# A change to a kernel

A Trainium2 kernel in raw Bass. Each change is traced through the code before it is run; then its result is given, and at the end why.

## The inputs

From the reference program:

~~~python
D_MODEL = 1024
BATCH = 1
SEQ = 1024
DEPTH = 1
DEC_BATCH = 1
DEC_SEQ = 64
PAST_LEN = 2048
CHUNK = 64
Q_BLOCK = 128
MIX_WIDTH = D_MODEL
DIFF_WIDTH = MIX_WIDTH // 2
SB_WIDTH = MIX_WIDTH - DIFF_WIDTH
DIFF_HEADS = 4
DIFF_QK_DIM = 64
DIFF_V_DIM = DIFF_WIDTH // DIFF_HEADS
DIFF_QK_WIDTH = DIFF_HEADS * 2 * DIFF_QK_DIM
SB_HEADS = 8
SB_HEAD_DIM = SB_WIDTH // SB_HEADS
IN_WIDTH = 2 * DIFF_QK_WIDTH + DIFF_WIDTH + 3 * SB_WIDTH
D_FF = -(-8 * D_MODEL // (3 * 256)) * 256
RMS_EPS = 1e-6
NEG_INF = -1e30
kernel_name = 'hymba_diff_stickbreak_stream_step'
_drawn_inputs = setup_inputs
def setup_inputs(seed: int = 0) -> dict:
    key = jax.random.key(seed)
    ks = jax.random.split(key, 20)
    f32 = jnp.float32
    nrm = lambda k, shape, scale: jax.random.normal(k, shape, f32) * scale
    return {
        'x_prompt': nrm(ks[0], (BATCH, SEQ, D_MODEL), 1.0),
        'x_sample': nrm(ks[1], (DEC_BATCH, DEC_SEQ, D_MODEL), 1.0),
        'cache_diff_k': nrm(ks[2], (DEPTH, DEC_BATCH, PAST_LEN, DIFF_HEADS, 2 * DIFF_QK_DIM), 1.0),
        'cache_diff_v': nrm(ks[3], (DEPTH, DEC_BATCH, PAST_LEN, DIFF_HEADS, DIFF_V_DIM), 1.0),
        'cache_sb_k': nrm(ks[4], (DEPTH, DEC_BATCH, PAST_LEN, SB_HEADS, SB_HEAD_DIM), 1.0),
        'cache_sb_v': nrm(ks[5], (DEPTH, DEC_BATCH, PAST_LEN, SB_HEADS, SB_HEAD_DIM), 1.0),
        'norm_attn_g': 1.0 + nrm(ks[6], (DEPTH, D_MODEL), 0.02),
        'w_in': nrm(ks[7], (DEPTH, D_MODEL, IN_WIDTH), D_MODEL ** -0.5),
        'lambda_q1': nrm(ks[8], (DEPTH, DIFF_QK_DIM), 0.1),
        'lambda_k1': nrm(ks[9], (DEPTH, DIFF_QK_DIM), 0.1),
        'lambda_q2': nrm(ks[10], (DEPTH, DIFF_QK_DIM), 0.1),
        'lambda_k2': nrm(ks[11], (DEPTH, DIFF_QK_DIM), 0.1),
        'diff_subln_g': 1.0 + nrm(ks[12], (DEPTH, DIFF_V_DIM), 0.02),
        'w_out': nrm(ks[13], (DEPTH, MIX_WIDTH, D_MODEL), MIX_WIDTH ** -0.5),
        'norm_ffn_g': 1.0 + nrm(ks[14], (DEPTH, D_MODEL), 0.02),
        'w_gate': nrm(ks[15], (DEPTH, D_MODEL, D_FF), D_MODEL ** -0.5),
        'w_up': nrm(ks[16], (DEPTH, D_MODEL, D_FF), D_MODEL ** -0.5),
        'w_down': nrm(ks[17], (DEPTH, D_FF, D_MODEL), D_FF ** -0.5),
        'norm_final_g': 1.0 + nrm(ks[18], (D_MODEL,), 0.02),
    }
def setup_inputs(seed=0):
    import zlib
    import numpy as np
    out = dict(_drawn_inputs(seed))
    spreads = {}
    factors = {'norm_attn_g': 2.734,
     'lambda_k1': 8.0,
     'lambda_q2': 8.0,
     'diff_subln_g': 6.046,
     'norm_ffn_g': 4.566,
     'norm_final_g': 8.402,
     'cache_diff_k': 8.0,
     'cache_diff_v': 8.0}
    for name, (base, spread) in spreads.items():
        noise = np.random.default_rng([zlib.crc32(name.encode()), seed]).standard_normal(out[name].shape)
        drawn = base * np.exp(spread * noise) if base else spread * noise
        out[name] = __import__('jax').numpy.asarray(drawn.astype(out[name].dtype))
    for name, factor in factors.items():
        out[name] = (out[name] * factor).astype(out[name].dtype)
    return out
~~~

## The kernel

This version passes the check below. Parts that the changes do not touch are left out, as marked.

~~~python
import itertools
import math
from contextlib import ExitStack
import concourse.bass as bass
from concourse import mybir
F32 = mybir.dt.float32
F32R = mybir.dt.float32r
ALU = mybir.AluOpType
ACT = mybir.ActivationFunctionType
AX = mybir.AxisListType
P = 128
CHUNK = 64
# ... lines 13 to 15 left out
BANK = 512
# ... lines 17 to 19 left out
    t0, n = tiles[i]
    return prompt[t0:t0 + n, :] if i < len(tiles) - 1 else sample[0:n, :]
def norm_rows_act(nc, act, src, junk, sumsq, done, count):
    if count:
        act.wait_ge(done, count)
    nc.scalar.activation(junk, src, ACT.Square, accum_out=sumsq).then_inc(done, 1)
# ... lines 26 to 30 left out
    tiles = token_tiles(t["seq"], t["dec"])
    dec = t["dec"]
    NT, T = len(tiles), t["seq"] + dec
    D = t["x_prompt"].shape[1]
    KD = D // P
    NG = t["w_in"].shape[1] // BANK
    w_in = t["w_in"].rearrange("(k p) n -> p k n", p=P)
    with ExitStack() as ctx:
        def sbuf(name, shape, dtype=F32):
            return ctx.enter_context(nc.sbuf_tensor(name, shape, dtype))
        def psum(name, shape):
            return ctx.enter_context(nc.psum_tensor(name, shape, F32))
        def sem(name):
            return ctx.enter_context(nc.semaphore(name))
        x_sb = sbuf("x_sb", [P, 3, D])
        xn = sbuf("xn", [P, 2, D])
        squares = sbuf("squares", [P, D])
        g_sb = sbuf("g_sb", [P, D])
        sumsq = sbuf("sumsq", [P, NT])
# ... lines 50 to 54 left out
        w_hi, w_lo = ([t["shared"][:, (2 * b + a) * KD * BANK:(2 * b + a + 1) * KD * BANK]
                       .rearrange("p (k n) -> p k n", k=KD) for b in range(2)] for a in range(2))
# ... lines 57 to 62 left out
        g_loaded = sem("g_loaded")
        squared = sem("squared")
        rstd_done = sem("rstd_done")
# ... lines 66 to 68 left out
        n_lo = sem("n_lo")
        w_hi_done = sem("w_hi_done")
        w_lo_done = sem("w_lo_done")
# ... lines 72 to 74 left out
        summed = sem("summed")
# ... lines 76 to 133 left out
            def square(i):
                n = tiles[i][1]
                act.wait_ge(x_loaded[i % 3], 16 * (i // 3 + 1))
                norm_rows_act(nc, act, x_sb[0:n, i % 3], squares[0:n], sumsq[0:n, i:i + 1], squared, i)
# ... lines 138 to 282 left out
    t0, n = token_tiles(t["seq"], t["dec"])[i]
    half = t["mixed1"].shape[1]
    landed = t["m_loaded"][i % 2]
# ... lines 286 to 291 left out
    seq, dec, past = t["seq"], t["dec"], t["past"]
    NU, ND, SPU = 8, 4, 5
# ... lines 294 to 374 left out
        for kind, table in (("prep", prep_at), ("shift", shift_at), ("wout", wout_at)):
# ... lines 376 to 397 left out
    raw_landed = []
    for e, (kind, piece) in enumerate(raw_list):
        raw_landed.append((raw_landed[e - RAW] if e >= RAW else 0) + 16 * raw_loads(kind, piece))
    with ExitStack() as ctx:
        def sbuf(name, shape, dtype=F32):
            return ctx.enter_context(nc.sbuf_tensor(name, shape, dtype))
        def psum(name, shape):
            return ctx.enter_context(nc.psum_tensor(name, shape, F32))
        def sem(name):
            return ctx.enter_context(nc.semaphore(name))
# ... lines 408 to 420 left out
        raw = t["staging"][:].rearrange("p (s i n) -> p s i n", s=RAW, n=P)
# ... lines 422 to 436 left out
        raw_loaded = t["raw_loaded"]
# ... lines 438 to 1010 left out
def mix(nc, t):
    tiles = token_tiles(t["seq"], t["dec"])
    NT = len(tiles)
    D = t["x_prompt"].shape[1]
# ... lines 1015 to 1020 left out
    with ExitStack() as ctx:
        def sbuf(name, shape, dtype=F32):
            return ctx.enter_context(nc.sbuf_tensor(name, shape, dtype))
        def psum(name, shape):
            return ctx.enter_context(nc.psum_tensor(name, shape, F32))
        def sem(name):
            return ctx.enter_context(nc.semaphore(name))
# ... lines 1028 to 1036 left out
        g_sb = sbuf("g3", [P, D])
        sumsq = sbuf("sumsq3", [P, NT])
# ... lines 1039 to 1046 left out
        h_loaded = [sem(f"h_loaded{i}") for i in range(NT)]
        g_loaded = sem("g_loaded3")
# ... lines 1049 to 1056 left out
        multiplied = sem("multiplied")
        h_added = sem("h_added")
        lows_added = sem("lows_added")
        squared = sem("squared3")
        rstd_done = sem("rstd_done3")
# ... lines 1062 to 1065 left out
        n_hi, n_lo, sums = t["n_hi"], t["n_lo"], t["sums"]
# ... lines 1067 to 1071 left out
            def load_h(j):
                m = tiles[j][1]
                if j >= 3:
                    sp.wait_ge(h_stored[j % 3], 16 * (j // 3))
                    sp.wait_ge(normed, j - 2)
                sp.dma_start(h_ring[0:m, j % 3], split_rows(tiles, t["x_prompt"], t["x_sample"], j)) \
                    .then_inc(h_loaded[j], 16)
# ... lines 1079 to 1100 left out
            def row_norm(i):
                n = tiles[i][1]
                pool.wait_ge(squared, i + 1)
                rstd_pool(nc, pool, ms[0:n, i:i + 1], sumsq[0:n, i:i + 1], rstd[0:n, i:i + 1],
                          t["neg_half"][0:n, 0:1], D, rstd_done, i)
# ... lines 1106 to 1229 left out
        def _(pe):
# ... lines 1231 to 1250 left out
            for i in range(NT):
# ... lines 1252 to 1255 left out
                for j in range(2):
# ... lines 1257 to 1259 left out
                    for k in range(KD):
# ... lines 1261 to 1271 left out
                        b_hi, b_lo = (x[:, k, j * BANK:(j + 1) * BANK] for x in (wo_hi, wo_lo))
                        nc.tensor.matmul(out, mT_hi[:, i % 2, k, 0:n], b_hi, start=(k == 0), stop=False)
                        nc.tensor.matmul(out, mT_hi[:, i % 2, k, 0:n], b_lo, start=False, stop=False)
                        last = nc.tensor.matmul(out, mT_lo[:, i % 2, k, 0:n], b_hi, start=False, stop=(k == KD - 1))
# ... lines 1276 to 1285 left out
def feed(nc, t):
    seq, dec = t["seq"], t["dec"]
    tiles = token_tiles(seq, dec)
    NT, T = len(tiles), seq + dec
    D = t["x_prompt"].shape[1]
    KD = D // P
    HK = KD // 2
    TH = t["half"]
    near = seq - TH
    CW = TH // 2
    WIDTH = HK * TH
    NF = t["w_gate"].shape[1] // P
    NU = NF
# ... lines 1299 to 1307 stand in the diff
        def psum(name, shape):
            return ctx.enter_context(nc.psum_tensor(name, shape, F32))
        def sem(name):
            return ctx.enter_context(nc.semaphore(name))
        staging, shared, blocks, raw_n, spare = t["staging"], t["shared"], t["blocks"], t["raw_n"], t["spare"]
        part_late = sbuf("part_late", [P, 2 * WIDTH], F32R)
        areas = t["areas"] + [part_late[:]]
        part_hi, part_lo = ([x[:, s * WIDTH:(s + 1) * WIDTH].rearrange("p (k n) -> p k n", k=HK) for x in areas]
# ... lines 1316 to 1323 left out
        aux = sbuf("aux", [P, TH + HK * P])
        first = aux[:, 0:TH]
        s4 = aux[:, TH:].rearrange("p (k n) -> p k n", n=P)
        s1, s2 = (staging[:, 2 * D + a * HK * P:2 * D + (a + 1) * HK * P].rearrange("p (k n) -> p k n", k=HK)
                  for a in range(2))
        pair_raw = t["pair_raw"]
# ... lines 1330 to 1354 stand in the diff
        n_hi, n_lo, sums = t["n_hi"], t["n_lo"], t["sums"]
        pair_loaded = t["pair_loaded"]
        w_sums = sem("w_sums")
        w_hi_done = sem("w_hi_done4")
        w_lo_done = sem("w_lo_done4")
        multiplied = sem("multiplied4")
# ... lines 1361 to 1366 left out
        c22_done = sem("c22_done")
        c21_done = sem("c21_done")
# ... lines 1369 to 1385 stand in the diff
        y_stored = sem("y_stored")
        block = ctx.enter_context(nc.Block())
# ... lines 1388 to 1390 left out
        def product_source(m):
            u, s = divmod(m, NPROD)
            a11, a12, a21, a22 = raw_parts(u)
            return ((a11, 0), (a12, 0), (s2, 2), (s1, 1), (a21, 3), (a22, 0), (s4, 4))[s]
        def done(u, s):
            return NPROD * u + s + 1
        @block.sync
        def _(sp):
            def load(u):
                if u == 1:
                    sp.wait_ge(n_lo, 3)
                    sp.wait_ge(sums, 6)
                elif u >= 2:
# ... lines 1404 to 1471 stand in the diff
            for m in range(M):
                pool.wait_ge(w_hi_done, m + 1)
# ... lines 1474 to 1493 stand in the diff
                u, s = divmod(m, NPROD)
                src, needs = product_source(m)
# ... lines 1496 to 1504 left out
            def split_n(k):
                src = (spare, raw_n[0][0], raw_n[0][1], raw_n[1][0], raw_n[1][1])[k - 2]
                if k < 6:
                    act.wait_ge(sums, (4, 3, 5, 6)[k - 2])
                nc.scalar.copy(part_hi[k], src).then_inc(n_hi, 1)
            def keep_first(u):
                if u >= 1:
                    act.wait_ge(p16_done, u)
                act.wait_ge(multiplied, done(u, 0))
                nc.scalar.copy(two(first), bank(u, 0)).then_inc(first_done, 1)
# ... lines 1515 to 1530 stand in the diff
            split_w(2)
            split_n(3)
            split_w(3)
            for n in range(M):
                u, s = divmod(n, NPROD)
# ... lines 1536 to 1538 left out
                    split_n(4 + s)
                if n + RING - 2 < M:
# ... lines 1541 to 1553 stand in the diff
                rest = slice(near, TH)
                b11, b12, b21, b22 = raw_n[0][0], raw_n[0][1], raw_n[1][0], raw_n[1][1]
                if k == 0:
                    nc.vector.tensor_tensor(b11[:, :, rest], b12[:, :, rest], b11[:, :, rest],
                                            ALU.subtract).then_inc(sums, 1)
                elif k == 1:
                    dve.wait_ge(sums, 3)
                    nc.vector.tensor_tensor(spare[:, :, rest], b22[:, :, rest], b11[:, :, rest],
                                            ALU.subtract).then_inc(sums, 1)
# ... lines 1563 to 1569 left out
            def split_n(k):
                src = (spare, raw_n[0][0], raw_n[0][1], raw_n[1][0], raw_n[1][1])[k - 2]
                dve.wait_ge(n_hi, k + 1)
                nc.vector.tensor_tensor(part_lo[k], src, part_hi[k].bitcast(F32), ALU.subtract).then_inc(n_lo, 1)
            def sum_w(u, k):
                a11, a12, a21, a22 = raw_parts(u)
# ... lines 1576 to 1583 left out
                dst, x, y, op = ((s1, a21, a22, ALU.add), (s2, s1, a11, ALU.subtract),
# ... lines 1585 to 1588 left out
            def sum_12(u):
                dve.wait_ge(multiplied, done(u, 1))
                dve.wait_ge(first_done, u + 1)
                if u == 0:
                    dve.wait_ge(n_lo, 4)
                if u == 1:
                    dve.wait_ge(n_lo, 5)
                if u % 2 == 0 and u >= 2:
                    dve.wait_ge(hidden_done, u // 2)
                if u % 2 == 1 and u >= 3:
                    dve.wait_ge(hidden_stored, 16 * (u // 2))
                nc.vector.tensor_tensor(two(out(u)[:, 0]), bank(u, 1), two(first), ALU.add).then_inc(c11_done, 1)
            def sum_16(u):
                dve.wait_ge(multiplied, done(u, 2))
                nc.vector.tensor_tensor(two(out(u)[:, 1]), bank(u, 2), two(first), ALU.add).then_inc(p16_done, 1)
            def sum_167(u):
                dve.wait_ge(multiplied, done(u, 4))
                dve.wait_ge(p16_done, u + 1)
                nc.vector.tensor_tensor(two(out(u)[:, 2]), bank(u, 4), two(out(u)[:, 1]),
                                        ALU.add).then_inc(p167_done, 1)
            def sum_165(u):
                c12 = two(out(u)[:, 1])
                nc.vector.tensor_tensor(c12, bank(u, 3), c12, ALU.add).then_inc(p165_done, 1)
# ... lines 1612 to 1615 left out
            def sum_1674(u):
                dve.wait_ge(multiplied, done(u, 5))
                c21 = two(out(u)[:, 2])
                nc.vector.tensor_tensor(c21, bank(u, 5), c21, ALU.add).then_inc(c21_done, 1)
            def sum_1653(u):
                dve.wait_ge(multiplied, done(u, 6))
                dve.wait_ge(p165_done, u + 1)
                c12 = two(out(u)[:, 1])
                nc.vector.tensor_tensor(c12, bank(u, 6), c12, ALU.add).then_inc(c12_done, 1)
            def hidden_values(u):
# ... lines 1626 to 1646 stand in the diff
            sum_n(1)
            sum_w(0, 0)
# ... lines 1649 to 1654 left out
            for u in range(NU):
# ... lines 1656 to 1659 left out
                    sum_w(0, 3)
                    split_n(5)
# ... lines 1662 to 1667 stand in the diff
                if u == 0:
                    split_n(6)
                    sum_w(1, 0)
                    sum_w(1, 1)
                if u + 1 < NU:
                    sum_w(u + 1, 2)
                sum_1674(u)
                if u + 1 < NU:
                    sum_w(u + 1, 3)
# ... lines 1677 to 1690 stand in the diff
            def product(u, s):
                m = NPROD * u + s
                if m >= 4:
                    old, r = divmod(m - 4, NPROD)
                    read = (first_done, c11_done, p16_done, c22_done, p167_done, c21_done, c12_done)[r]
                    pe.wait_ge(read, old + 1)
                if u == 0:
                    pe.wait_ge(n_lo, s + 1)
                pe.wait_ge(w_lo_done, m + 1)
                w_hi, w_lo = ring[m % RING]
                for c in range(2):
                    cols = slice(c * CW, (c + 1) * CW)
                    res = bank(u, s)[:, c]
                    for k in range(HK):
                        x_hi, x_lo = part_hi[s][:, k, cols], part_lo[s][:, k, cols]
                        nc.tensor.matmul(res, w_hi[:, k], x_hi, start=(k == 0), stop=False)
# ... lines 1707 to 1758 stand in the diff
    T = t["seq"] + t["dec"]
    with (
        nc.sbuf_tensor("ident", [P, P], F32) as ident,
        nc.sbuf_tensor("neg_half", [P, 4], F32) as neg_half,
        nc.sbuf_tensor("lam", [P, 8], F32) as lam,
        nc.semaphore("lam_dve") as lam_dve,
        nc.sbuf_tensor("staging", [P, 3 * D], F32) as staging,
        nc.sbuf_tensor("shared", [P, 2 * D * D // P], F32R) as shared,
        nc.semaphore("m_loaded0") as m_loaded0,
        nc.semaphore("m_loaded1") as m_loaded1,
# ... lines 1769 to 1771 left out
        nc.semaphore("parts_split_lo") as n_lo,
        nc.semaphore("part_sums") as sums,
        ExitStack() as ctx,
    ):
        stored = [ctx.enter_context(nc.semaphore(f"stored{i}")) for i in range(4)]
        raw_loaded = [ctx.enter_context(nc.semaphore(f"raw_loaded{i}")) for i in range(6)]
# ... lines 1778 to 1781 left out
        t["md"] = staging[:, 0:D].rearrange("p (s n) -> p s n", s=2)
        t["ms_raw"] = staging[:, D:2 * D].rearrange("p (s k n) -> p s k n", s=2, n=P)
        t["m1"] = staging[0:t["dec"], 2 * D:2 * D + half]
        t["squares_m"] = staging[:, 2 * D + half:3 * D]
        t["mixedT"] = nc.dram_tensor("mixedT", (half, T), F32, kind="Internal").ap()
        t["m_loaded"] = [m_loaded0, m_loaded1]
        t["pair_loaded"] = [pair_loaded0, pair_loaded1]
# ... lines 1789 to 1795 stand in the diff
        t["stored_all"] = [16 * len(range(s, outputs, 4)) for s in range(4)]
        t["raw_order"] = [4, 5] + sorted(range(4), key=lambda s: (s - outputs) % 4)
        t["wo_hi"], t["wo_lo"] = (shared[:, a:a + D * D // P].rearrange("p (k n) -> p k n", n=D)
                                  for a in (0, D * D // P))
        with nc.semaphore("cleared") as cleared, nc.Block() as block:
# ... lines 1801 to 1811 left out
        WIDTH = HK * TH
        with (
            nc.sbuf_tensor("blocks", [P, 5 * WIDTH], F32) as blocks,
            nc.sbuf_tensor("parts_early", [P, 6 * WIDTH], F32R) as parts_early,
        ):
# ... lines 1817 to 1820 left out
            areas = [parts_early[:, i * 2 * WIDTH:(i + 1) * 2 * WIDTH] for i in range(3)]
# ... lines 1822 to 1840 left out
    seq, dec, past, D = xp.shape[1], xs.shape[1], ck.shape[2], xp.shape[2]
# ... lines 1842 to 1855 left out
        rows = seq if "prompt" in name else dec
        shape = out_shapes.get(name, (rows, half))
# ... lines 1858 to 1865 left out
        for kind in "kv":
# ... lines 1867 to 1883 left out
~~~

## The check

Each version is built for the chip and then run in the instruction-level simulator with its race detector on. The run must end, and the outputs must be finite and agree with the reference within bounds. A version can fail by a data race, a semaphore race, a deadlock, NaN or inf, wrong values, a read of memory that it has not written, or a refusal by the build. The simulator fills memory that was never written with NaN and refuses most reads of bytes that still belong to an earlier tile. The race detector takes semaphore waits and drains, with what follows from them, as order. Queue order serves between TensorE's matmuls and transposes, except in the row-tile case below; on another engine it does not order a compute instruction's write after an earlier compute instruction's read, whatever the distance. It also counts as data races, when nothing orders them, two engines on one PSUM bank and 32-partition quadrant, reads included; two matmuls from different row tiles of one tiling mode into one bank and quadrant; and two Pool instructions in which different Q7 cores both read or both write the same 16 partitions, the cores being counted from each operand's start partition. A wait on an engine's compute instruction covers its earlier compute instructions. Most reads of SBUF or PSUM bytes last written under another tensor's name are refused, padding included.

## Change 1, to the kernel above

~~~diff
--- before.py
+++ after.py
@@ -1299,9 +1299,33 @@
     NPROD = 7
     M = NPROD * NU
     RING = 6
-    G = NF // 2
-    NY = 2 * NT
     AREAS = 7
+    NP = NF // 2
+    HT = seq // 2
+    TT = HT // P
+    GROUPS = [range(k, min(k + 4, NP)) for k in range(0, NP, 4)]
+    NG = len(GROUPS)
+    SLOTS, RAWS, NBANK = 12, 4, 6
+    EXTRA = NPROD
+    entries = []
+    for q in range(NPROD):
+        for ks in GROUPS:
+            entries += [(q, k) for k in ks]
+            if q == 0:
+                entries += [(EXTRA, k) for k in ks]
+    NE = len(entries)
+    TAKEN_BY = (("y11", "y12", "y21", "y22"), ("y11",), ("y12",), ("y12", "y21", "y22"), ("y12", "y22"),
+                ("y21", "y22"), ("y21",))
+    entry_of = {what: e for e, what in enumerate(entries)}
+    a_count = list(itertools.accumulate(int(q != EXTRA) for q, _ in entries))
+    def steps_until(q, k):
+        return ((q % NPROD) * NG + k // 4 + 1) * TT
+    def summed(name, q, r):
+        return TT * sum(name in names for names in TAKEN_BY[:q]) + r + 1
+    def step_of(q, r):
+        return (q * NG + NG - 1) * TT + r + 1
+    def last_group(q):
+        return entry_of[q, GROUPS[-1][0]]
     with ExitStack() as ctx:
         def sbuf(name, shape, dtype=F32):
             return ctx.enter_context(nc.sbuf_tensor(name, shape, dtype))
@@ -1330,25 +1354,37 @@
         gate = blocks[:, 3 * WIDTH:3 * WIDTH + 4 * TH].rearrange("p (b n) -> p b n", n=TH)
         hidden = blocks[:, 4 * WIDTH:4 * WIDTH + 4 * TH].rearrange("p (b n) -> p b n", n=TH)
         ps = psum("ps_up", [P, 4, 2, BANK])
-        ps_y = ps[:].rearrange("p a b n -> p (a b) n")
         def bank(u, s):
             return ps[:, (NPROD * u + s) % 4, :, 0:CW]
         def two(x):
             return x.rearrange("p (c n) -> p c n", c=2)
+        s_sums = blocks[:, 0:4 * HT].rearrange("p (b n) -> p b n", n=HT)
+        t_sums = blocks[:, WIDTH:WIDTH + 2 * D].rearrange("p (f n) -> p f n", f=2)
+        even, odd = (blocks[:, 4 * WIDTH + f * T:4 * WIDTH + (f + 1) * T] for f in range(2))
         h_all = blocks[:, 0:NT * D].rearrange("p (i n) -> p i n", n=D)
-        squares, g_sb = staging[:, 2 * D:3 * D], staging[:, D:2 * D]
-        def hT_place(f):
-            return 1 if f and f % 2 == 0 else 0
-        def hT_count(f):
-            return f // 2 if hT_place(f) else (f + 3) // 2
-        def hT_raw(f):
-            return blocks[:, NT * D:NT * D + T] if hT_place(f) else staging[:, 0:T]
-        def wd_raw(f):
-            return aux[:, 0:D] if f % 2 else staging[:, 2 * D:3 * D]
-        def area(f):
-            x = areas[f % AREAS]
-            hi, lo, w_hi, w_lo = itertools.accumulate((0, T + dec, T - dec, D))
-            return x[:, hi:hi + T + dec], x[:, lo:lo + T - dec], x[:, w_hi:w_hi + D], x[:, w_lo:w_lo + D]
+        ps_y = ps[:].rearrange("p a b n -> p (a b) n")
+        sample_raw = blocks[:, NT * D:NT * D + NF * dec].rearrange("p (f n) -> p f n", n=dec)
+        sample = part_late[:, 0:2 * NF * dec].rearrange("p (f n) -> p f n", n=2 * dec)
+        g_sb = sbuf("g4", [P, D])
+        squares = ps_y[:, 2:4].rearrange("p a n -> p (a n)")
+        raw_landed = []
+        for e, (q, k) in enumerate(entries):
+            raw_landed.append((raw_landed[e - RAWS] if e >= RAWS else 0) + (16 if q == EXTRA else 32))
+        norm_order = list(range(TT)) + [NT - 1] + list(range(TT, NT - 1))
+        def norm_entry(i):
+            return last_group(4) + 6 + norm_order.index(i)
+        def raw(e):
+            s = e % RAWS
+            x = staging[:, s * D:(s + 1) * D] if s < 3 else aux[:, 0:D]
+            return x[:, 0:HT], x[:, HT:]
+        def slot(e):
+            s = e % SLOTS
+            x = areas[s // 2][:, s % 2 * WIDTH:]
+            return [x[:, j * BANK:(j + 1) * BANK] for j in range(4)]
+        def result(n):
+            return ps_y[:, (4 + n % NBANK) % 8]
+        def sample_result(j):
+            return ps_y[:, 2 + j]
         sumsq = sbuf("sumsq4", [P, NT])
         ms = sbuf("ms4", [P, NT])
         rstd = sbuf("rstd4", [P, NT])
@@ -1369,17 +1405,26 @@
         c12_done = sem("c12_done")
         hidden_done = sem("hidden_done")
         hidden_stored = sem("hidden_stored")
-        hT_loaded = [sem(f"hT_loaded{i}") for i in range(2)]
-        wd_loaded = [sem(f"wd_loaded{i}") for i in range(2)]
-        f_hi = sem("f_hi")
-        h_lo = sem("h_lo")
-        h_lo_s = sem("h_lo_s")
-        wd_lo_done = sem("wd_lo_done")
+        wd_loaded = sem("wd_loaded")
+        t_made = sem("t_made")
+        t_stored = sem("t_stored")
+        s_made = sem("s_made")
+        s_stored = sem("s_stored")
+        raw_loaded = [sem(f"raw_loaded4{i}") for i in range(RAWS)]
+        a_hi_done = sem("a_hi_done")
+        a_lo_done = sem("a_lo_done")
+        b_hi_done = sem("b_hi_done")
+        b_lo_done = sem("b_lo_done")
+        sample_loaded = sem("sample_loaded")
+        sample_hi_done = sem("sample_hi_done")
+        sample_lo_done = sem("sample_lo_done")
+        sample_done = sem("sample_done")
+        sample_low = sem("sample_low")
+        sample_added = sem("sample_added")
+        step_done = sem("step_done")
+        corners = {name: sem(f"{name}_summed") for name in ("y11", "y12", "y21", "y22")}
         h_loaded = [sem(f"h_back{i}") for i in range(NT)]
         g_loaded = sem("g_loaded4")
-        y_done = sem("y_done")
-        y_added = sem("y_added")
-        lows_added = sem("lows_added4")
         squared = sem("squared4")
         rstd_done = sem("rstd_done4")
         y_normed = sem("y_normed")
@@ -1404,68 +1449,99 @@
                     sp.wait_ge(w_lo_done, NPROD * (u - 2) + 6)
                     sp.wait_ge(w_sums, 4 * (u - 1))
                 load_pair(t, sp, u, pair_raw[u % 2])
+            def load_weights(p):
+                sp.wait_ge(n_lo, AREAS)
+                if p:
+                    sp.wait_ge(t_stored, 16 * p)
+                src = t["w_down"].rearrange("(f p) n -> p f n", p=P)[:, 2 * p:2 * p + 2]
+                sp.dma_start(t_sums, src).then_inc(wd_loaded, 16)
+            def store_t(p):
+                sp.wait_ge(t_made, 4 * (p + 1))
+                sp.dma_start(t["t_dram"][p], t_sums).then_inc(t_stored, 16)
             def store_hidden(p):
                 sp.wait_ge(hidden_done, p + 1)
-                dst = t["hT_dram"].rearrange("(f p) n -> p f n", p=P)[:, 2 * p:2 * p + 2]
-                sp.dma_start(dst, hidden.rearrange("p (f b) n -> p f (b n)", f=2)).then_inc(hidden_stored, 16)
-            def load_f(f):
-                if f == 0:
+                dst = t["s_dram"][:, p].rearrange("j p n -> p j n")
+                both = hidden.rearrange("p (f b) n -> p f (b n)", f=2)
+                sp.dma_start(dst[:, 0:2], both[:, :, 0:HT]).then_inc(hidden_stored, 16)
+                sp.dma_start(dst[:, 6], odd[:, HT:seq]).then_inc(hidden_stored, 16)
+                sp.dma_start(t["sample_dram"][:, 2 * p:2 * p + 2], both[:, :, seq:T]).then_inc(hidden_stored, 16)
+            def store_s(p):
+                sp.wait_ge(s_made, 4 * (p + 1))
+                dst = t["s_dram"][:, p].rearrange("j p n -> p j n")
+                sp.dma_start(dst[:, 2:6], s_sums).then_inc(s_stored, 16)
+            def load_entry(e):
+                q, k = entries[e]
+                if e < 2:
                     sp.wait_ge(w_lo_done, NPROD * (NU - 2) + 6)
                     sp.wait_ge(w_sums, 4 * (NU - 1))
-                if f == 1:
-                    sp.wait_ge(h_lo, f)
-                    sp.wait_ge(h_lo_s, f)
-                if f == 2:
-                    sp.wait_ge(hidden_stored, 16 * (NU // 2))
-                if f >= 3:
-                    sp.wait_ge(h_lo, f - 1)
-                    sp.wait_ge(h_lo_s, f - 1)
-                sp.wait_ge(hidden_stored, 16 * (f // 2 + 1))
-                sp.dma_start(hT_raw(f), t["hT_dram"][f * P:(f + 1) * P, :]).then_inc(hT_loaded[hT_place(f)], 16)
-                if f == 0:
+                elif e == 2:
                     sp.wait_ge(w_lo_done, NPROD * (NU - 1) + 4)
                     sp.wait_ge(w_sums, 4 * NU)
-                if f == 1:
+                elif e == 3:
+                    sp.wait_ge(w_lo_done, M)
                     sp.wait_ge(p16_done, NU)
-                if f >= 2:
-                    sp.wait_ge(wd_lo_done, f - 1)
-                sp.dma_start(wd_raw(f), t["w_down"][f * P:(f + 1) * P, :]).then_inc(wd_loaded[f % 2], 16)
+                else:
+                    sp.wait_ge(a_lo_done, a_count[e - RAWS])
+                    sp.wait_ge(b_lo_done, e - RAWS + 1)
+                a_raw, b_raw = raw(e)
+                landed = raw_loaded[e % RAWS]
+                if q != EXTRA:
+                    sp.wait_ge(hidden_stored, 48 * (k + 1))
+                    sp.wait_ge(s_stored, 16 * (k + 1))
+                    sp.dma_start(a_raw, t["s_dram"][q, k]).then_inc(landed, 16)
+                rows = [t["w_down"][f * P:(f + 1) * P] for f in (2 * k, 2 * k + 1)]
+                t_even, t_odd = t["t_dram"][k, :, 0], t["t_dram"][k, :, 1]
+                left, right = slice(0, HT), slice(HT, D)
+                if 3 <= q < NPROD:
+                    sp.wait_ge(t_stored, 16 * (k + 1))
+                src = (rows[0][:, left], rows[1][:, left], rows[1][:, right], t_odd[:, right], t_even[:, left],
+                       t_even[:, right], t_odd[:, left], rows[0][:, right])[q]
+                sp.dma_start(b_raw, src).then_inc(landed, 16)
             def load_h(i):
                 t0, n = tiles[i]
                 if i == 0:
-                    sp.wait_ge(n_lo, AREAS)
+                    sp.wait_ge(s_stored, 16 * NP)
+                if i == 2:
+                    sp.wait_ge(t_stored, 16 * NP)
                 if i == 4:
                     sp.wait_ge(w_lo_done, M)
                 if i == 6:
                     sp.wait_ge(hidden_done, NU // 2)
                 if i == 8:
-                    sp.wait_ge(hidden_stored, 16 * (NU // 2))
+                    sp.wait_ge(hidden_stored, 48 * NP)
                 sp.wait_ge(t["h_stored"][i % 3], 16 * (i // 3 + 1))
                 sp.dma_start(h_all[0:n, i], t["h_dram"][t0:t0 + n, :]).then_inc(h_loaded[i], 16)
-            load(1)
-            for p in range(NU // 2):
-                for u in (2 * p + 2, 2 * p + 3):
-                    if u < NU:
-                        load(u)
-                if p == NU // 2 - 1:
-                    for i in range(4):
-                        load_h(i)
-                    load_f(0)
-                    load_h(4)
-                    load_h(5)
-                    load_f(1)
-                store_hidden(p)
-            for i in range(6, NT):
-                load_h(i)
-            for f in range(2, NF):
-                load_f(f)
-            sp.wait_ge(h_lo, NF)
-            sp.dma_start(g_sb, t["norm_final_g"].partition_broadcast(P)).then_inc(g_loaded, 16)
-            for i in range(NT):
+            def store_y(i):
                 n = tiles[i][1]
-                sp.wait_ge(y_normed, i + 1)
+                sp.wait_ge(y_normed, norm_order.index(i) + 1)
                 sp.dma_start(split_rows(tiles, t["y_prompt"], t["y_sample"], i), h_all[0:n, i]) \
                     .then_inc(y_stored, 16)
+            load(1)
+            for p in range(NP):
+                if 2 * p + 2 < NU:
+                    load(2 * p + 2)
+                load_weights(p)
+                if 2 * p + 3 < NU:
+                    load(2 * p + 3)
+                else:
+                    for e in range(RAWS):
+                        load_entry(e)
+                store_t(p)
+                store_hidden(p)
+                store_s(p)
+            sp.wait_ge(hidden_stored, 48 * NP)
+            sp.wait_ge(s_made, 4 * NP)
+            sp.dma_start(sample_raw, t["sample_dram"]).then_inc(sample_loaded, 16)
+            sp.dma_start(g_sb[:], t["norm_final_g"].partition_broadcast(P)).then_inc(g_loaded, 16)
+            for e in range(RAWS, NE):
+                load_entry(e)
+                if e - RAWS < NT:
+                    load_h(e - RAWS)
+                for i in norm_order[:TT + 1]:
+                    if e == min(norm_entry(i) + 6, NE - 1):
+                        store_y(i)
+            for i in norm_order[TT + 1:]:
+                store_y(i)
             sp.wait_ge(y_stored, 16 * NT)
         @block.gpsimd
         def _(pool):
@@ -1474,20 +1550,24 @@
                 w_hi, w_lo = ring[m % RING]
                 nc.gpsimd.tensor_tensor(w_lo, product_source(m)[0], w_hi.bitcast(F32),
                                         ALU.subtract).then_inc(w_lo_done, 1)
-            for f in range(NF):
-                hT_hi, hT_lo, w_hi, w_lo = area(f)
-                pool.wait_ge(f_hi, 2 * f + 1)
-                nc.gpsimd.tensor_tensor(hT_hi[:, T:], hT_raw(f)[:, seq:], hT_hi[:, seq:T].bitcast(F32),
-                                        ALU.subtract).then_inc(h_lo_s, 1)
-                nc.gpsimd.tensor_tensor(hT_lo, hT_raw(f)[:, 0:seq], hT_hi[:, 0:seq].bitcast(F32),
-                                        ALU.subtract).then_inc(h_lo, 1)
-                pool.wait_ge(f_hi, 2 * f + 2)
-                nc.gpsimd.tensor_tensor(w_lo, wd_raw(f), w_hi.bitcast(F32), ALU.subtract).then_inc(wd_lo_done, 1)
-            for i in range(NT):
+            def low_a(e):
+                hi, lo, _, _ = slot(e)
+                pool.wait_ge(a_hi_done, a_count[e])
+                nc.gpsimd.tensor_tensor(lo, raw(e)[0], hi.bitcast(F32), ALU.subtract).then_inc(a_lo_done, 1)
+            def row_norm(c):
+                i = norm_order[c]
                 n = tiles[i][1]
-                pool.wait_ge(squared, i + 1)
+                pool.wait_ge(squared, c + 1)
                 rstd_pool(nc, pool, ms[0:n, i:i + 1], sumsq[0:n, i:i + 1], rstd[0:n, i:i + 1],
-                          t["neg_half"][0:n, 0:1], D, rstd_done, i)
+                          t["neg_half"][0:n, 0:1], D, rstd_done, c)
+            for e, (q, k) in enumerate(entries):
+                if q != EXTRA:
+                    low_a(e)
+                for c, i in enumerate(norm_order[:TT + 1]):
+                    if e == norm_entry(i) + 1:
+                        row_norm(c)
+            for c in range(TT + 1, NT):
+                row_norm(c)
         @block.scalar
         def _(act):
             def split_w(m):
@@ -1515,16 +1595,28 @@
             def gate_values(u):
                 act.wait_ge(c12_done, u + 1)
                 nc.scalar.activation(gate, gate, ACT.Silu).then_inc(gate_done, 1)
-            def split_f(f):
-                hT_hi, _, w_hi, _ = area(f)
-                if f < AREAS:
-                    act.wait_ge(multiplied, done(NU - 1, f))
+            def high(e):
+                q, k = entries[e]
+                if e < SLOTS:
+                    act.wait_ge(multiplied, done(NU - 1, e // 2))
                 else:
-                    act.wait_ge(y_done, NY * ((f - AREAS) // 2 + 1))
-                act.wait_ge(hT_loaded[hT_place(f)], 16 * hT_count(f))
-                nc.scalar.copy(hT_hi[:, 0:T], hT_raw(f)).then_inc(f_hi, 1)
-                act.wait_ge(wd_loaded[f % 2], 16 * (f // 2 + 1))
-                nc.scalar.copy(w_hi, wd_raw(f)).then_inc(f_hi, 1)
+                    act.wait_ge(step_done, steps_until(*entries[e - SLOTS]))
+                act.wait_ge(raw_loaded[e % RAWS], raw_landed[e])
+                a_hi, _, b_hi, _ = slot(e)
+                if q != EXTRA:
+                    nc.scalar.copy(a_hi, raw(e)[0]).then_inc(a_hi_done, 1)
+                nc.scalar.copy(b_hi, raw(e)[1]).then_inc(b_hi_done, 1)
+            def high_sample():
+                act.wait_ge(sample_loaded, 16)
+                nc.scalar.copy(sample[:, :, 0:dec], sample_raw).then_inc(sample_hi_done, 1)
+            def square(c):
+                i = norm_order[c]
+                n = tiles[i][1]
+                act.wait_ge(sample_added, 2)
+                if i < NT - 1:
+                    for name, q in (("y12", 4), ("y11", 1)) if i < TT else (("y21", NPROD - 1), ("y22", 5)):
+                        act.wait_ge(corners[name], summed(name, q, i % TT))
+                norm_rows_act(nc, act, h_all[0:n, i], squares[0:n], sumsq[0:n, i:i + 1], squared, c)
             split_w(0)
             split_w(1)
             split_n(2)
@@ -1541,13 +1633,15 @@
                     split_w(n + RING - 2)
                 if s == 1 and u % 2 == 1:
                     gate_values(u - 1)
-            for f in range(NF):
-                split_f(f)
-            act.wait_ge(wd_lo_done, NF)
-            for i in range(NT):
-                n = tiles[i][1]
-                act.wait_ge(y_added, NY * (G - 1) + 2 * (i + 1))
-                norm_rows_act(nc, act, h_all[0:n, i], squares[0:n], sumsq[0:n, i:i + 1], squared, i)
+            for e in range(NE):
+                high(e)
+                if e == SLOTS - 1:
+                    high_sample()
+                for c, i in enumerate(norm_order[:TT + 1]):
+                    if e == norm_entry(i):
+                        square(c)
+            for c in range(TT + 1, NT):
+                square(c)
         @block.vector
         def _(dve):
             def sum_n(k):
@@ -1626,21 +1720,65 @@
                 dve.wait_ge(gate_done, u // 2 + 1)
                 dve.wait_ge(c12_done, u + 1)
                 nc.vector.tensor_tensor(hidden, hidden, gate, ALU.mult).then_inc(hidden_done, 1)
-            def add_tile(g, i):
+            def sum_s(p):
+                dve.wait_ge(hidden_done, p + 1)
+                if p == 0:
+                    dve.wait_ge(n_lo, AREAS)
+                else:
+                    dve.wait_ge(s_stored, 16 * p)
+                a11, a21, a12, a22 = even[:, 0:HT], even[:, HT:seq], odd[:, 0:HT], odd[:, HT:seq]
+                d4, d2, d1, d3 = (s_sums[:, b] for b in range(4))
+                nc.vector.tensor_tensor(d1, a21, a22, ALU.add).then_inc(s_made, 1)
+                nc.vector.tensor_tensor(d3, a11, a21, ALU.subtract).then_inc(s_made, 1)
+                dve.wait_ge(s_made, 4 * p + 1)
+                nc.vector.tensor_tensor(d2, d1, a11, ALU.subtract).then_inc(s_made, 1)
+                dve.wait_ge(s_made, 4 * p + 3)
+                nc.vector.tensor_tensor(d4, a12, d2, ALU.subtract).then_inc(s_made, 1)
+            def sum_t(p):
+                dve.wait_ge(wd_loaded, 16 * (p + 1))
+                b11, b12, b21, b22 = (t_sums[:, f, a:a + HT] for f in range(2) for a in (0, HT))
+                nc.vector.tensor_tensor(b11, b12, b11, ALU.subtract).then_inc(t_made, 1)
+                dve.wait_ge(t_made, 4 * p + 1)
+                nc.vector.tensor_tensor(b12, b22, b12, ALU.subtract).then_inc(t_made, 1)
+                dve.wait_ge(t_made, 4 * p + 2)
+                nc.vector.tensor_tensor(b22, b22, b11, ALU.subtract).then_inc(t_made, 1)
+                dve.wait_ge(t_made, 4 * p + 3)
+                nc.vector.tensor_tensor(b21, b21, b22, ALU.subtract).then_inc(t_made, 1)
+            def low_b(e):
+                _, _, hi, lo = slot(e)
+                dve.wait_ge(b_hi_done, e + 1)
+                nc.vector.tensor_tensor(lo, raw(e)[1], hi.bitcast(F32), ALU.subtract).then_inc(b_lo_done, 1)
+            def low_sample():
+                dve.wait_ge(sample_hi_done, 1)
+                nc.vector.tensor_tensor(sample[:, :, dec:2 * dec], sample_raw, sample[:, :, 0:dec].bitcast(F32),
+                                        ALU.subtract).then_inc(sample_lo_done, 1)
+            def add_result(q, r):
+                ps = result(TT * q + r)
+                places = {"y11": h_all[:, r, 0:HT], "y12": h_all[:, r, HT:D],
+                          "y21": h_all[:, TT + r, 0:HT], "y22": h_all[:, TT + r, HT:D]}
+                dve.wait_ge(step_done, step_of(q, r))
+                if q == 0:
+                    dve.wait_ge(h_loaded[r], 16)
+                    dve.wait_ge(h_loaded[TT + r], 16)
+                for name in TAKEN_BY[q]:
+                    if summed(name, q, r) > TT:
+                        dve.wait_ge(corners[name], summed(name, q, r) - TT)
+                    place = places[name]
+                    nc.vector.tensor_tensor(place, ps, place, ALU.add).then_inc(corners[name], 1)
+            def add_sample():
+                dve.wait_ge(sample_done, 2)
+                dve.wait_ge(h_loaded[NT - 1], 16)
+                for j in range(2):
+                    hh = h_all[0:dec, NT - 1, j * BANK:(j + 1) * BANK]
+                    nc.vector.tensor_tensor(hh, sample_result(j)[dec:2 * dec], hh, ALU.add).then_inc(sample_low, 1)
+                for j in range(2):
+                    hh = h_all[0:dec, NT - 1, j * BANK:(j + 1) * BANK]
+                    dve.wait_ge(sample_low, j + 1)
+                    nc.vector.tensor_tensor(hh, sample_result(j)[0:dec], hh, ALU.add).then_inc(sample_added, 1)
+            def final_norm(c):
+                i = norm_order[c]
                 n = tiles[i][1]
-                if g == 0:
-                    dve.wait_ge(h_loaded[i], 16)
-                for j in range(2):
-                    y = NY * g + 2 * i + j
-                    dve.wait_ge(y_done, y + 1)
-                    hh = h_all[0:n, i, j * BANK:(j + 1) * BANK]
-                    if i == NT - 1:
-                        nc.vector.tensor_tensor(hh, ps_y[n:2 * n, (4 + y) % 8], hh, ALU.add).then_inc(lows_added, 1)
-                        dve.wait_ge(lows_added, 2 * g + j + 1)
-                    nc.vector.tensor_tensor(hh, ps_y[0:n, (4 + y) % 8], hh, ALU.add).then_inc(y_added, 1)
-            def final_norm(i):
-                n = tiles[i][1]
-                dve.wait_ge(rstd_done, 2 * (i + 1))
+                dve.wait_ge(rstd_done, 2 * (c + 1))
                 nc.vector.scalar_tensor_tensor(h_all[0:n, i], h_all[0:n, i], rstd[0:n, i:i + 1], g_sb[0:n],
                                                ALU.mult, ALU.mult).then_inc(y_normed, 1)
             sum_n(0)
@@ -1662,6 +1800,8 @@
                 elif u + 1 < NU:
                     sum_w(u + 1, 0)
                     sum_w(u + 1, 1)
+                if u % 2:
+                    sum_t(u // 2)
                 sum_167(u)
                 sum_165(u)
                 sum_1675(u)
@@ -1677,14 +1817,26 @@
                 sum_1653(u)
                 if u % 2:
                     hidden_values(u)
-            for g in range(G - 1):
-                for i in range(NT):
-                    add_tile(g, i)
-            dve.wait_ge(g_loaded, 16)
-            for i in range(NT):
-                add_tile(G - 1, i)
-                if i >= 1:
-                    final_norm(i - 1)
+                    sum_s(u // 2)
+            for e in range(NE):
+                low_b(e)
+                if e == SLOTS - 1:
+                    low_sample()
+                for q in range(NPROD - 1):
+                    r = e - last_group(q) - 4
+                    if 0 <= r < TT:
+                        add_result(q, r)
+                    if q == 2 and r == TT:
+                        add_sample()
+                for c, i in enumerate(norm_order[:TT + 1]):
+                    if e == norm_entry(i) + 2:
+                        if c == 0:
+                            dve.wait_ge(g_loaded, 16)
+                        final_norm(c)
+            for r in range(TT):
+                add_result(NPROD - 1, r)
+                if r >= 1:
+                    final_norm(TT + r)
             final_norm(NT - 1)
         @block.tensor
         def _(pe):
@@ -1707,52 +1859,65 @@
                         nc.tensor.matmul(res, w_hi[:, k], x_lo, start=False, stop=False)
                         last = nc.tensor.matmul(res, w_lo[:, k], x_hi, start=False, stop=(k == HK - 1))
                 last.then_inc(multiplied, 1)
-            def free_bank(y):
-                if y < 2:
+            def free_bank(n):
+                if n < 2:
                     pe.wait_ge(c22_done, NU)
-                elif y < 4:
+                elif n < 4:
                     pe.wait_ge(p167_done, NU)
-                elif y < 6:
+                elif n < 6:
                     pe.wait_ge(c21_done, NU)
-                elif y < 8:
-                    pe.wait_ge(c12_done, NU)
                 else:
-                    pe.wait_ge(y_added, y - 7)
-            def down(g):
-                fs = (2 * g, 2 * g + 1)
-                for f in fs:
-                    pe.wait_ge(h_lo, f + 1)
-                    pe.wait_ge(h_lo_s, f + 1)
-                    pe.wait_ge(wd_lo_done, f + 1)
-                for i in range(NT):
-                    t0, n = tiles[i]
-                    for j in range(2):
-                        y = NY * g + 2 * i + j
-                        free_bank(y)
-                        res = ps_y[:, (4 + y) % 8]
-                        cols = slice(j * BANK, (j + 1) * BANK)
-                        for f in fs:
-                            hT_hi, hT_lo, w_hi, w_lo = area(f)
-                            b_h, b_l = w_hi[:, cols], w_lo[:, cols]
-                            start, stop = f == fs[0], f == fs[1]
-                            if i == NT - 1:
-                                both = hT_hi[:, t0:t0 + 2 * n]
-                                if start:
-                                    nc.tensor.matmul(res, both, b_h, start=True, stop=False)
-                                    nc.tensor.matmul(res[0:n], both[:, 0:n], b_l, start=False, stop=False)
-                                else:
-                                    nc.tensor.matmul(res[0:n], both[:, 0:n], b_l, start=False, stop=False)
-                                    last = nc.tensor.matmul(res, both, b_h, start=False, stop=True)
-                                continue
-                            nc.tensor.matmul(res, hT_hi[:, t0:t0 + n], b_h, start=start, stop=False)
-                            nc.tensor.matmul(res, hT_hi[:, t0:t0 + n], b_l, start=False, stop=False)
-                            last = nc.tensor.matmul(res, hT_lo[:, t0:t0 + n], b_h, start=False, stop=stop)
-                        last.then_inc(y_done, 1)
+                    q, r = divmod(n - NBANK, TT)
+                    last = TAKEN_BY[q][-1]
+                    pe.wait_ge(corners[last], summed(last, q, r))
+            def down(q, g, r):
+                if g == 0:
+                    free_bank(TT * q + r)
+                res = result(TT * q + r)
+                for k in GROUPS[g]:
+                    e = entry_of[q, k]
+                    if r == 0:
+                        pe.wait_ge(a_lo_done, a_count[e])
+                        pe.wait_ge(b_lo_done, e + 1)
+                    a_hi, a_lo, b_hi, b_lo = slot(e)
+                    rows = slice(r * P, (r + 1) * P)
+                    nc.tensor.matmul(res, a_hi[:, rows], b_hi, start=(k == 0), stop=False)
+                    nc.tensor.matmul(res, a_hi[:, rows], b_lo, start=False, stop=False)
+                    last = nc.tensor.matmul(res, a_lo[:, rows], b_hi, start=False, stop=(k == NP - 1))
+                last.then_inc(step_done, 1)
+            def down_sample(q, k, j, first, final):
+                e = entry_of[q, k]
+                if q == EXTRA:
+                    pe.wait_ge(b_lo_done, e + 1)
+                f = 2 * k + (1 if q in (1, 2) else 0)
+                both = sample[:, f]
+                _, _, b_hi, b_lo = slot(e)
+                res = sample_result(j)
+                if first:
+                    nc.tensor.matmul(res, both, b_hi, start=True, stop=False)
+                    nc.tensor.matmul(res[0:dec], both[:, 0:dec], b_lo, start=False, stop=False)
+                    return
+                nc.tensor.matmul(res[0:dec], both[:, 0:dec], b_lo, start=False, stop=False)
+                last = nc.tensor.matmul(res, both, b_hi, start=False, stop=final)
+                if final:
+                    last.then_inc(sample_done, 1)
             for u in range(NU):
                 for s in range(NPROD):
                     product(u, s)
-            for g in range(G):
-                down(g)
+            for q in range(NPROD):
+                for g in range(NG):
+                    for r in range(TT):
+                        if r == TT - 1 and q < 3:
+                            if q == 0 and g == 0:
+                                pe.wait_ge(sample_lo_done, 1)
+                                pe.wait_ge(c12_done, NU)
+                            for k in GROUPS[g]:
+                                if q == 0:
+                                    down_sample(0, k, 0, k == 0, False)
+                                    down_sample(EXTRA, k, 1, k == 0, False)
+                                else:
+                                    down_sample(q, k, q - 1, False, k == NP - 1)
+                        down(q, g, r)
 def encoder_step(nc, t):
     D = t["x_prompt"].shape[1]
     tiles = token_tiles(t["seq"], t["dec"])
@@ -1789,7 +1954,10 @@
         t["n_hi"], t["n_lo"], t["sums"] = n_hi, n_lo, sums
         t["h_stored"] = [ctx.enter_context(nc.semaphore(f"h_stored{i}")) for i in range(3)]
         t["h_dram"] = nc.dram_tensor("h_dram", (T, D), F32, kind="Internal").ap()
-        t["hT_dram"] = nc.dram_tensor("hT_dram", (t["w_gate"].shape[1], T), F32, kind="Internal").ap()
+        pairs = t["w_gate"].shape[1] // (2 * P)
+        t["s_dram"] = nc.dram_tensor("s_dram", (7, pairs, P, t["seq"] // 2), F32, kind="Internal").ap()
+        t["t_dram"] = nc.dram_tensor("t_dram", (pairs, P, 2, D), F32, kind="Internal").ap()
+        t["sample_dram"] = nc.dram_tensor("sample_dram", (P, 2 * pairs, t["dec"]), F32, kind="Internal").ap()
         t["stored"], t["raw_loaded"], t["o_stored"] = stored, raw_loaded, o_stored
         outputs = 6 * len(tiles)
         t["stored_qk"] = [16 * len(range(s, 2 * len(tiles), 4)) for s in range(4)]
~~~

### Trace

1. Hunks in order.
 - Constants: NP, HT, TT, GROUPS, SLOTS 12, RAWS 4, NBANK 6, the entry list, and counting helpers.
 - Buffers: `s_sums`, `t_sums`, `even`/`odd` and `sample_raw` in `blocks`, `sample` in `part_late`, new tensor `g4`, and `squares` in PSUM banks 2 and 3. `raw(e)`, `slot(e)` and `result(n)` replace the old areas.
 - Semaphores: the hT/wd/y set goes. The t, s, a, b, sample, step and corner sets come.
 - SP: `load_weights`, `store_t`, `store_s`, `load_entry`, `store_y`. `store_hidden` now issues three DMAs on `hidden_stored`.
 - Pool: `low_a`, `row_norm`. ACT: `high`, `high_sample`, `square`.
 - DVE: `sum_s`, `sum_t`, `low_b`, `low_sample`, `add_result`, `add_sample`.
 - PE: a seven-product down projection plus `down_sample`.
 - Driver: three DRAM tensors replace `hT_dram`.

2. Sizes. D=1024 and T=1088. D_FF=2816, so NF=NU=22 and NP=11. TT=4 and NG=3. With TH=544 (half of T; its line is left out), WIDTH=2176 and `blocks` has 10880 columns. `s_sums` is 0..2048, `t_sums` 2176..4224, `even` 8704..9792 and `odd` 9792..10880. `sample_raw` ends at 9216+1408=10624, inside. A slot takes 4*512=2048 of 2176 columns. `sample` takes 2816 of 4352.

3. SBUF space. The printed large tensors are 12288+65536+43520+52224+17408+4224+4096 = 199296 bytes. About 13.5 KB stays below about 208 KiB. Other allocations are left out, so no exact total is possible. Growth is 4 KiB.

4. PSUM banks. `result(n)` cycles 4,5,6,7,0,1. The samples use 2 and 3. The last unit's products are at (147+s)%4: s=3 on banks 4,5, s=4 on 6,7, s=5 on 0,1 and s=6 on 2,3. `free_bank` waits for c22, p167 and c21 in that order, and the sample path has `pe.wait_ge(c12_done, NU)`. At n=6 divmod gives (0,0) and the wait is y22>=1, the last reader of n=0. At n=27 divmod(21,4)=(5,1) gives y22>=4*3+2=14, which `add_result(5,1)` makes. These close. `squares` on banks 2,3 is preceded by `act.wait_ge(sample_added, 2)`.

5. Slots. Entry 12 waits for `steps_until(0,0)`=4, which is `down(0,0,3)`, issued after the samples of that group. Could this deadlock? `high_sample` follows `high(11)` and `low_sample` follows `low_b(11)`, both before entry 12. The sample load stands before `load_entry(4)` on SP. No cycle.

6. `high_sample` writes `part_late` while ACT has waited only for product 5 of the last unit. Is product 6 still reading it? `sample_loaded` follows `hidden_stored` 48*11=528, the full total. That needs `hidden_done` 11, `c12_done` 22, and `multiplied` at done(21,6). The order follows.

7. `t_sums`. Load 0 waits for `n_lo` 7, load p for `t_stored` 16*p. `sum_t` chains its in-place writes with `t_made` 4p+1, 4p+2, 4p+3. `store_t` waits for 4(p+1). `s_sums` has `s_stored` 16*p and the s_made chain. Both close.

8. SP loop against DVE. DVE's `sum_t(p)` at u=2p+1 needs `load_weights(p)`, issued after `load(2p+2)`, which waits for w_lo_done 14p+6 and w_sums 8p+4. Both are reached without unit 2p+1's later DVE work. No deadlock there. At p=10, `load_entry(3)` waits for `w_lo_done` M and `p16_done` 22, and neither needs `store_s(10)`.

9. Who protects `hidden` from being overwritten during its stores? Each `store_hidden(p)` now carries three `.then_inc(hidden_stored, 16)`: the first HT columns, `odd[:, HT:seq]`, and the sample columns. The total per pair is 48. `load_entry` uses `48 * (k + 1)`. The DVE side in `sum_12` lies between hunks and is unchanged: `dve.wait_ge(hidden_stored, 16 * (u // 2))`.

10. By hand:
 - u=1: no wait, first use.
 - u=3: the wait is >=16 while the three DMAs of pair 0 bring up to 48. Any one of them, or a mixture of their engine increments, meets it.
 - u=5: >=32, which pair 0 alone satisfies. Pair 1's stores are not waited for at all.
 - u=21: >=160, against the 480 needed.

11. Does anything else order these three DMAs? On SP they are issued back to back, with no wait between. The Trainium skill (DMA: Bandwidth & Descriptors) states that completion is not FIFO per issuing engine, and that DMAs in flight sharing one semaphore can fill each other's count. `store_s(0)` uses another semaphore, and DVE waits for that one only in `sum_s(1)`, after `sum_12(3)`. None of DVE's waits for `s_stored`, `t_made` and pair loads ahead of `sum_12(3)` proves their completion. SP's first wait on `hidden_stored` is `load_entry(0)`, in the last pair. Nothing closes it.

12. Consequence. At u=3 the wait itself is ambiguous: three unordered increments can meet 16. The writes behind it, `two(out(3)[:, 0])` and then `out(3)[:, 1]`, go into bytes which those stores may still be reading, provided odd units use `hidden` (the `out` line is left out, but the wait on `hidden_stored` for odd u points there). The sample store reads columns 1024..1088 of `even` and of `odd`; those of `even` lie inside the quarter that `sum_16` writes.

13. Remaining places. `raw_landed` adds 32 or 16 per entry and waits for the whole. Its ring is guarded by `a_lo_done` and `b_lo_done`. Raw 3 over `first` and `s4` waits for M and `p16_done` 22. The h loads wait for `s_stored`, `t_stored`, w_lo_done, hidden_done and 48*NP. Sample halves use even f for q=0 and EXTRA, odd f for q=1,2. These hold.

14. Weighing. The stale 16 per pair in `sum_12` is met on every schedule from u=3, before `down` or `down_sample` runs. It is at once a semaphore race (the wait) and a data race (the write after it). The wait comes first in program order and fits three unordered increments on one count, so a semaphore race is the forecast. A data race on `hidden` is the close second.

Verdict before the run: it fails with a semaphore race (chance of passing: 6 in 100).

### Result

The version failed with a semaphore race.

~~~text
SemaphoreRace: DVE (I-11601) waits for semaphore $217 hidden_stored >= 16, which can be met by SP (I-9183) (incremented it to 16) and also by SP (I-9185) (incremented it to 48): on hardware the wait may pass after either.
~~~

## Trying a fix

Steps 9 to 12 found this fault: `sum_12` waits for 16 where pair 0's SP stores raise `hidden_stored` to 48, so I-9183's 16 and I-9185's 48 both satisfy DVE's I-11601. The repair must count three stores per pair in that wait.

~~~diff
--- before.py
+++ after.py
@@ -1691,5 +1691,5 @@
                     dve.wait_ge(hidden_done, u // 2)
                 if u % 2 == 1 and u >= 3:
-                    dve.wait_ge(hidden_stored, 16 * (u // 2))
+                    dve.wait_ge(hidden_stored, 48 * (u // 2))
                 nc.vector.tensor_tensor(two(out(u)[:, 0]), bank(u, 1), two(first), ALU.add).then_inc(c11_done, 1)
             def sum_16(u):
~~~

At u=3 the wait becomes 48, at u=21 it becomes 480: every store of the earlier pairs has landed before `hidden` is overwritten. `hidden_done` then orders each new pair's stores after that wait, which also separates the counts for `load_entry`. SP issues the needed stores before the next pair's loads, so no cycle is expected. The down projection has not run yet, and a race or wrong value there is the remaining risk. Chance of passing: 87 in 100.

The patched version passed the check.

The run confirms the wait and that nothing behind it fails; the patched version was not run on a chip. On SP the order is, more exactly, that pair 0's stores are issued after `load(2)` and `load(3)` and before `load(4)`, and neither of those two earlier loads waits for `sum_12(3)`. The patch cures the fault: the three stores and all of the change stay, and DVE only waits for the stores of the earlier pairs. No other printed wait on `hidden_stored` needs mending. That `sum_12` overwrites `hidden`, as the forecast has it, rests on the left-out `out` line and is likely.

## Why change 1 failed

The Trainium skill's DMA page gives the rule: completion is not FIFO per issuing engine, and DMAs in flight together that share a semaphore can fill each other's count. Before the change, one store per pair added 16, so the old factor asked for every earlier store. A chip is exposed too: DVE could overwrite `hidden` while a store still reads it (not run; the line defining `out` is left out).

The trace in hindsight. The forecast was right, and by the real cause. Steps 9 to 11 decided it, and they hold. Step 12 rests on the left-out `out` line, as it says; step 6 leans on left-out lines for which product reads `part_late`. The data race ranked second was not reported, and the patched version passed with no such race. The `48 * (k + 1)` waits stand unchanged in the patched version: each pair's stores now come after a DVE wait that counts all earlier ones. The doubts that the trace closed on PSUM banks, slots, `t_sums` and deadlock agree with that pass.

To carry over. When one DMA is split into several that increment the same semaphore, recompute every wait on that semaphore, those outside the edited hunks and on other engines included: each must ask for the full total of all DMAs up to the last one it relies on, and no later DMA may be able to fill that count.
